# A change to a kernel

A Trainium2 kernel in raw Bass. Each change is traced through the code before it is run; then its result is given, and at the end why.

## The inputs

From the reference program:

~~~python
D_MODEL = 1024
BATCH = 1
SEQ = 512
DEPTH = 1
DEC_BATCH = 8
DEC_SEQ = 8
PAST_LEN = 1024
PAGE_SIZE = 128
N_HEADS = 16
N_KV_HEADS = 4
HEAD_DIM = D_MODEL // N_HEADS
GROUP = N_HEADS // N_KV_HEADS
WINDOW = 128
ATTN_BLOCK = WINDOW
D_ATTN = N_HEADS * HEAD_DIM
D_KV = N_KV_HEADS * HEAD_DIM
REC_HEADS = 8
REC_DK = 128
REC_DV = D_MODEL // REC_HEADS
D_REC_K = REC_HEADS * REC_DK
D_REC_V = REC_HEADS * REC_DV
REC_CHUNK = 64
D_FF = 4 * D_MODEL
N_MOD = 6
EPS = 1e-6
MASK_VALUE = -1e30
IN_SIZES = (D_ATTN, D_KV, D_KV, D_REC_K, D_REC_K, D_REC_V, D_REC_V, D_MODEL, D_MODEL)
IN_COLS = sum(IN_SIZES)
kernel_name = 'hybrid_swa_sink_alibi_hgrn2_adaln_step'
_drawn_inputs = setup_inputs
def setup_inputs(seed: int = 0) -> dict:
    key = jax.random.key(seed)
    ks = jax.random.split(key, 22)
    w_buf = min(WINDOW, PAST_LEN)
    def nrm(k, shape, scale):
        return jax.random.normal(k, shape, jnp.float32) * scale
    return {
        'x_prompt': nrm(ks[0], (BATCH, SEQ, D_MODEL), 1.0),
        'x_sample': nrm(ks[1], (DEC_BATCH, DEC_SEQ, D_MODEL), 1.0),
        'cache_win_k': nrm(ks[2], (DEPTH, DEC_BATCH, w_buf, N_KV_HEADS, HEAD_DIM), 1.0),
        'cache_win_v': nrm(ks[3], (DEPTH, DEC_BATCH, w_buf, N_KV_HEADS, HEAD_DIM), 1.0),
        'state_hgrn': nrm(ks[4], (DEPTH, DEC_BATCH, REC_HEADS, REC_DK, REC_DV), 0.3),
        'c_prompt': nrm(ks[5], (BATCH, D_MODEL), 1.0),
        'c_sample': nrm(ks[6], (DEC_BATCH, D_MODEL), 1.0),
        'norm_mix': 1.0 + nrm(ks[7], (DEPTH, D_MODEL), 0.02),
        'norm_mlp': 1.0 + nrm(ks[8], (DEPTH, D_MODEL), 0.02),
        'w_ada': nrm(ks[9], (DEPTH, D_MODEL, N_MOD * D_MODEL), 0.5 * D_MODEL ** -0.5),
        'b_ada': nrm(ks[10], (DEPTH, N_MOD * D_MODEL), 0.02),
        'w_in': nrm(ks[11], (DEPTH, D_MODEL, IN_COLS), D_MODEL ** -0.5),
        'attn_sinks': nrm(ks[12], (DEPTH, N_HEADS), 0.5),
        'hgrn_lb_logits': nrm(ks[13], (DEPTH, D_REC_K), 0.5),
        'hgrn_norm': 1.0 + nrm(ks[14], (DEPTH, D_REC_V), 0.02),
        'w_out': nrm(ks[15], (DEPTH, D_MODEL, D_MODEL), D_MODEL ** -0.5),
        'w_up': nrm(ks[16], (DEPTH, D_MODEL, D_FF), D_MODEL ** -0.5),
        'w_down': nrm(ks[17], (DEPTH, D_FF, D_MODEL), D_FF ** -0.5),
        'final_norm': 1.0 + nrm(ks[18], (D_MODEL,), 0.02),
    }
def setup_inputs(seed=0):
    import zlib
    import numpy as np
    out = dict(_drawn_inputs(seed))
    spreads = {}
    factors = {'state_hgrn': 8.0,
     'norm_mix': 2.82,
     'norm_mlp': 6.358,
     'attn_sinks': 29.853,
     'hgrn_norm': 8.0,
     'final_norm': 8.563}
    for name, (base, spread) in spreads.items():
        noise = np.random.default_rng([zlib.crc32(name.encode()), seed]).standard_normal(out[name].shape)
        drawn = base * np.exp(spread * noise) if base else spread * noise
        out[name] = __import__('jax').numpy.asarray(drawn.astype(out[name].dtype))
    for name, factor in factors.items():
        out[name] = (out[name] * factor).astype(out[name].dtype)
    return out
~~~

## The kernel

This version passes the check below. Parts that the changes do not touch are left out, as marked.

~~~python
import concourse.bass as bass
from concourse import mybir
from contextlib import ExitStack
F32 = mybir.dt.float32
F32R = mybir.dt.float32r
U8 = mybir.dt.uint8
ALU = mybir.AluOpType
ACT = mybir.ActivationFunctionType
AX = mybir.AxisListType
P = 128
DM = 1024
KT = DM // P
SEQ = 512
NB, NT = 8, 8
SMP = NB * NT
TOK = SEQ + SMP
HALF = TOK // 2
TT = SEQ // P
HEADS, KV, HD = 16, 4, 64
GRP = HEADS // KV
WIN = 128
RH = 8
DFF = 4 * DM
EPS = 1e-6
UC = 256
UW = KT * UC
NSEQ = 1 + NB
SEG = dict(q=0, k=1024, v=1280, rq=1536, rf=2560, ri=3584, rg=4608, ga=5632, gr=6656)
LEVELS = (64, 32, 16, 8, 4, 2, 1)
NL = len(LEVELS)
QSCALE = 0.5 * P ** -0.5
LEAST = 1e-19
VN = dict(mix=0, mlp=8, hgrn=16, fin=24, lb=32, bada=40)
NVEC = 88
def units():
    w_in = [("k", 0), ("v", 0)] + [("q", i) for i in range(4)]
    for p in (0, 1):
        w_in += [("rf", p), ("rq", p), ("ri", p)]
    w_in += [("ga", i) for i in range(4)]
    for p in (2, 3):
        w_in += [("rf", p), ("rq", p), ("ri", p)]
    for p in range(4):
        w_in += [("gr", p), ("rg", p)]
    out = [("ada", i) for p in range(4) for i in (p, p + 4)]
    rest = [("ada", i) for i in range(8, 20)]
    for u in w_in:
        out.append(u)
        if rest:
            out.append(rest.pop(0))
    out += [("out", i) for i in range(4)]
    out += [("ada", i) for i in range(20, 24)]
    out += [("up", 0), ("up", 1)]
    for g in range(1, 8):
        out += [("up", 2 * g), ("up", 2 * g + 1), ("dn", 2 * g - 2), ("dn", 2 * g - 1)]
    return out + [("dn", 14), ("dn", 15)]
UNITS = units()
NTILES = dict(ada=1, v=5, ri=5, dn=4)
READER = dict(ada="dve", k="act", v="act", q="act", rf="act", ri="act", ga="act", gr="act", up="act",
              rq="tanh", rg="tanh", out="dve", dn="dve")
CHUNKS = dict(ada=1, v=2, ri=2, dn=2)
SUMMED = 4
CG = 32
FRONT = 8
ADA = [u for u, x in enumerate(UNITS) if x[0] == "ada"]
LATE = [u for u, x in enumerate(UNITS) if x[0] == "ada" and x[1] >= 20]
MID = [u for u in ADA if u >= FRONT and u not in LATE]
RING = [u for u in range(FRONT, len(UNITS)) if u not in ADA]
SLOT = {u: n % 2 for n, u in enumerate(RING)}
BEFORE = {u: RING[n - 2] for n, u in enumerate(RING) if n >= 2}
AFTER = {u: RING[n + 2] for n, u in enumerate(RING) if n + 2 < len(RING)}
JOINT = (("k", 0), ("up", 0))
class Tile:
    def __init__(self, t, u, kind, i, n, split):
        self.t, self.u, self.kind, self.i, self.n, self.split = t, u, kind, i, n, split
        self.pair = t % 2 + (2 if u < FRONT else 0)
def tiles():
    out, split = [], 0
    for u, (kind, i) in enumerate(UNITS):
        for n in range(NTILES.get(kind, 2)):
            out.append(Tile(len(out), u, kind, i, n, split))
        split += kind != "ada"
    return out
TILES = tiles()
SPLITS = [u for u, (kind, _) in enumerate(UNITS) if kind != "ada"]
LAST = {u: max(x.t for x in TILES if x.u == u) for u in range(len(UNITS))}
TANH = [x.t for x in TILES if x.kind in ("rq", "ga", "gr", "rg")]
def count_read(t, reader):
    if reader == "tanh":
        return TANH.index(t) + 1
    return sum(READER[x.kind] == reader for x in TILES[:t + 1])
PREP, SAMP = 4, 4 + NB
STEPS = SAMP + (HEADS // 2) * TT
def prep_slots():
    for s in range(PREP):
        yield [("a_score", s), ("a_max", s)]
def attention_slots():
    for s in range(PREP, STEPS + 3):
        ev = []
        if s >= PREP + 3:
            ev += [("a_turn", s - 3), ("a_put", s - 3)]
        if PREP + 2 <= s < STEPS + 2:
            ev += [("a_value", s - 2), ("a_scale", s - 2)]
        if PREP + 1 <= s < STEPS + 1:
            ev += [("a_probs", s - 1), ("a_take", s - 1)]
        if s < STEPS:
            ev = [("a_score", s)] + ev + [("a_max", s), ("a_exp", s)]
        yield ev
    yield [("win", 0)]
def hgrn_slots(pair):
    first, second = 2 * pair, 2 * pair + 1
    def at(n):
        return divmod(n, NL)[0] + first, n % NL
    yield [("g_start", first), ("g_diff", first, 0), ("g_diff", first, 1), ("g_exp", first, 0), ("g_diff", first, 2),
           ("g_operands", first, 0), ("g_exp", first, 1)]
    yield []
    yield []
    for r in (first, second):
        if r == second:
            yield []
        for k in range(NL + 2):
            ev = []
            if k == 0:
                ev += [("g_diag", r)]
            if k < NL:
                n = (r - first) * NL + k
                if n + 1 < 2 * NL:
                    ev += [("g_operands", *at(n + 1))]
                ev += [("g_level", r, k)]
                if n + 2 < 2 * NL:
                    ev += [("g_exp", *at(n + 2))]
                if n + 3 < 2 * NL:
                    ev += [("g_diff", *at(n + 3))]
            if k == 0 and r == second:
                ev += [("g_scale", first)]
            if k == 1:
                ev += [("g_hats", r)]
            if k == 2:
                ev += [("g_products", r)]
            if k == 3:
                ev += [("g_keys", r)]
            if k == 4:
                ev += [("g_state", r)]
            if k in (5, 6):
                ev += [("g_sample", r, k - 5)]
            if k == NL:
                ev += [("g_out", r)]
                if r == first:
                    ev += [("g_start", second)]
            if k == NL + 1:
                ev += [("g_norm", r)]
                if r == second:
                    ev += [("g_scale", r)]
            yield ev
def walk():
# ... lines 155 to 162 stand in the diff
            [hgrn_slots(3), first["gr", 0], first["gr", 2]]]
    def slot(t):
        while work and work[0][1] <= t:
            ev = next(work[0][0], None)
            if ev is not None:
                return ev
            work.pop(0)
        return []
    yield ("front",)
    k_tile = TILES[first["k", 0]]
    pairs = FRONT // 2
    for p in range(pairs):
        for x in TILES[2 * p:2 * p + 2]:
            yield ("mm", x, 0)
            yield ("ada_part", x)
        if p == 0:
            yield ("hi", 0)
            yield ("lo", 0, 0)
        for x in TILES[2 * p:2 * p + 2]:
            yield ("ada_sum", x)
            yield ("evac", x)
        if p == 0:
            yield ("norm",)
            yield ("load", AFTER[SPLITS[0]])
            yield ("load_mid", MID[0])
            yield ("caches",)
        if p >= 1:
            yield ("modulate", 0, 2 * (p - 1))
        if p >= 2:
            yield ("mm", k_tile, p - 2)
    yield ("modulate", 0, 2 * (pairs - 1))
# ... lines 194 to 199 stand in the diff
            for ev in work.pop(0)[0]:
                yield from ev
        joint = (x.kind, x.i) in JOINT
        if pending and joint:
            yield ("ada_sum", pending)
            yield ("evac", pending)
            pending = None
        if x.kind == "ada" and x.i == 20:
            n = SPLITS.index(UNITS.index(("up", 1)))
            yield ("hi", n)
            for q in range(4):
                yield ("lo", n, q)
            yield ("load", AFTER[SPLITS[n]])
        if x.kind == "ada" and x.i == 21:
            yield ("finish_stats", 1)
        if x.kind == "up" and x.i == 0 and x.n == 0:
            for k in range(0, KT, 2):
                yield ("modulate", 1, k)
        if x.kind == "q" and x.n == 0 and x.i == 1:
            yield ("tables",)
        for c in range(CHUNKS.get(x.kind, 4)):
            if x is not k_tile or c == 3:
                yield ("mm", x, c)
            if pending and c == (0 if x.kind == "ada" else 2 if x.kind != "v" and x.kind != "ri" else 1):
                yield ("ada_sum", pending)
                yield ("evac", pending)
                pending = None
# ... lines 227 to 234 stand in the diff
                    yield ("hi", x.split + 1)
                yield ("lo", x.split + 1, at)
                if at == 3 and SPLITS[x.split + 1] in AFTER:
                    yield ("load", AFTER[SPLITS[x.split + 1]])
            yield from slot(x.t)
        if turning is not None:
            yield ("y_turn", turning)
        if x.kind == "ada":
            yield ("ada_part", x)
            pending = x
        else:
# ... lines 246 to 251 stand in the diff
                yield ("merge", x, 0)
                yield ("merge", x, 1)
                merging = None
        if x.u in MID[:-1]:
            yield ("load_mid", MID[MID.index(x.u) + 1])
        if x.kind == "q" and x.n == 1:
            yield ("q_blocks", x.i)
        if x.kind == "q" and x.n == 1 and x.i == 2:
            yield ("masks",)
        if x.kind == "out":
            yield ("stats", 1, 2 * x.i + x.n)
        if x.kind == "dn" and x.i >= 14:
            turning = 4 * (x.i - 14) + x.n
            yield ("stats", 2, turning)
    yield ("finish_stats", 2)
    yield ("y_turn", KT - 1)
    yield ("y_put", KT - 1)
    yield ("final",)
def program(nc, a, o):
    w_in, w_ada = a["w_in"][0], a["w_ada"][0]
    spill = nc.dram_tensor("residual", [P, KT * TOK], F32).ap()
    ctx = ExitStack()
    with ctx:
        def sb(name, shape, dt=F32, stack=ctx):
            return stack.enter_context(nc.sbuf_tensor(name, shape, dt))
        def sem(name):
            return ctx.enter_context(nc.semaphore(name))
        ident = sb("ident", [P, P])
        ones = sb("ones", [P, P])
        levels = sb("levels", [P, NL, HALF], U8)
        resets = sb("resets", [P, TOK], U8)
        own_seq = sb("own_seq", [SMP, NB])
        vec = sb("vec", [P, NVEC])
        mods = sb("mods", [P, 6 * KT, NSEQ])
        cT = sb("cT", [P, KT, CG])
        collect = sb("collect", [P, NSEQ])
        part = [sb(f"part{i}", [P, UC]) for i in range(2)]
        sink = sb("sink", [P, HEADS])
        sink_s = sb("sink_s", [P, 1])
        eps = sb("eps", [P, 1])
        lb = sb("lb", [P, KT])
        omlb = sb("omlb", [P, KT])
        nomlb = sb("nomlb", [P, KT])
        small = sb("small", [P, 4, 6, 2])
        tmp_s = sb("tmp_s", [P, SMP])
        rbt = sb("rbt", [P, TT + 1])
        rb = sb("rb", [P, TOK])
        tmp = [sb(f"tmp{i}", [P, TOK]) for i in range(4)]
        hR = sb("hR", [P, 2, KT * TOK + SMP], F32R)
        raw = [sb(f"raw{i}", [P, UW]) for i in range(2)]
        wR = [sb(f"wR{i}", [P, 2, UW], F32R) for i in range(2)]
        xT = sb("xT", [P, KT, TOK])
        attnT = xT
        def stage(*tensors):
            st, out = ExitStack(), []
            for name, shape in tensors:
                out.append(sb(name, shape, F32, st))
            st.close()
            return out
        ZS = [2 * TOK, 2 * TOK, 2 * TOK, 5 * UC]
        (xn, cn, cgate, vrow, *ada) = stage(
            ("xn", [P, TT + 1, DM]), ("cn", [NSEQ, DM]), ("cgate", [NSEQ, DM]), ("vrow", [NVEC, P]),
            *[(f"ada{i}", [P, UW]) for i in range(FRONT)])
        (xhat0,) = stage(("xhat0", [P, KT, TOK]))
        (Kc, levels_f, resets_f, _, KcT, Qblk, _, Vc, biasP, dist, pr0, pr1, probsT, qT, kT, V, biasS, osb, mid) = stage(
            ("Kc", [P, NB, KV * HD]), ("levels_f", [P, NL * HALF]), ("resets_f", [P, TOK]),
            ("gap0", [P, sum(ZS) - NB * KV * HD - NL * HALF - TOK]),
            ("KcT", [P, NB, 2, P]), ("Qblk", [P, 2, NB, P]), ("gap1", [P, sum(ZS) - 4 * NB * P]),
            ("Vc", [P, NB, KV * HD]), ("biasP", [P, 2, 2 * P]), ("dist", [P, 2, 2 * P]),
            ("pr0", [P, 512]), ("pr1", [P, 512]), ("probsT", [P, 512]),
            ("qT", [P, KT, TOK]), ("kT", [P, 2, TOK]), ("V", [P, TT + 1, KV * HD]), ("biasS", [P, P + 120]),
            ("osb", [P, P]), ("mid", [P, UW]))
        probs = [pr0, pr1]
        g_names = []
        for s in range(2):
            g_names += [(f"b{s}", [P, 2, TOK]), (f"kr{s}", [P, 2, TOK]), (f"qs{s}", [P, 2, TOK]), (f"rv{s}", [P, TT + 1, UC])]
        (b0, kr0, qs0, rv0, b1, kr1, qs1, rv1, orec, D0, D1, D2, qt0, qt1, kt0, kt1, att, kh, eb, qh, khT, S, S0, S1, vblk) = stage(
            *g_names, ("orec", [P, KT, TOK]), ("D0", [P, TOK]), ("D1", [P, TOK]), ("D2", [P, TOK]), ("qt0", [P, HALF]), ("qt1", [P, HALF]),
            ("kt0", [P, TOK + SMP]), ("kt1", [P, TOK + SMP]), ("att", [P, TOK]), ("kh", [P, TOK]), ("eb", [P, TOK]),
            ("qh", [P, TOK]), ("khT", [P, TT + 1, P]), ("S", [P, TT, P]), ("S0", [P, NB, P]), ("S1", [P, NB, P]), ("vblk", [SMP, NB, P]))
# ... lines 332 to 353 left out
        s_act_free = sem("s_act_free")
# ... lines 355 to 370 left out
        s_qb = sem("s_qb")
        s_score, s_max, s_neg, s_exp = sem("s_score"), sem("s_max"), sem("s_neg"), sem("s_exp")
        s_pt, s_ptc, s_pv, s_o, s_ot, s_otc = (sem(n) for n in ("s_pt", "s_ptc", "s_pv", "s_o", "s_ot", "s_otc"))
# ... lines 374 to 386 left out
        s_dve, s_act, s_pool = sem("s_dve"), sem("s_act"), sem("s_pool")
        def ordered(eng, own, start=None):
            seen = dict(start or {})
            def done(ins, s=None, by=1):
                s = own if s is None else s
# ... lines 392 to 416 left out
        def prompt_step(s):
            hp, n = divmod(s - SAMP, TT)
# ... lines 419 to 422 left out
        def _(sp):
# ... lines 424 to 426 left out
            def load(u):
# ... lines 428 to 432 left out
                if kind == "q":
                    d = raw[SLOT[u]][:].rearrange("p (k j g c) -> p k j g c", j=2, g=2, c=HD)
                    for j in range(2):
                        for g in range(2):
                            h = (2 * (i // 2) + g) * GRP + 2 * (i % 2) + j
                            sp.dma_start(d[:, :, j, g, :], w_in[:, h * HD:(h + 1) * HD].rearrange("(k p) c -> p k c", p=P)).then_inc(s, 16)
# ... lines 439 to 447 left out
                else:
                    at = SEG[kind] + i * UC
                    src = w_in[:, at:at + UC]
                sp.dma_start(dst, src.rearrange("(k p) c -> p k c", p=P)).then_inc(s, 16)
            def front_loads():
# ... lines 453 to 455 left out
                for u in range(FRONT):
                    at = UNITS[u][1] * UC
                    sp.dma_start(ada[u][:].rearrange("p (k c) -> p k c", c=UC),
# ... lines 459 to 482 left out
            for ev, *x in walk():
# ... lines 484 to 503 left out
                elif ev == "g_start":
                    r = x[0]
                    if r == 0:
                        sp.wait_ge(s_win, (2 + 2 * NB) * 16)
                        sp.wait_ge(s_otc, STEPS - PREP)
# ... lines 509 to 539 left out
        def _(pe):
# ... lines 541 to 579 left out
            def tile_part(x, c):
                b0_, b1_ = 2 * x.pair, 2 * x.pair + 1
                if c == 0:
# ... lines 583 to 586 left out
                    if x.kind == "ada" and x.u < FRONT:
# ... lines 588 to 590 left out
                    elif x.kind == "ada":
# ... lines 592 to 594 left out
                if x.kind == "ada":
                    w = ada[x.u] if x.u < FRONT else late[LATE.index(x.u)] if x.u in LATE else mid
# ... lines 597 to 601 left out
                if x.kind in ("v", "ri"):
# ... lines 603 to 655 left out
            def a_score(s):
                if s >= 1:
                    pe.wait_ge(s_max, s)
                if s < PREP:
# ... lines 660 to 667 left out
                if s < SAMP:
                    b = s - PREP
# ... lines 670 to 685 left out
            def a_probs(s):
                pe.wait_ge(s_exp, s - PREP + 1)
                if s > PREP:
                    pe.wait_ge(s_ptc, s - PREP)
                p = probs[s % 2]
                if s < SAMP:
# ... lines 692 to 698 left out
            def a_value(s):
                pe.wait_ge(s_ptc, s - PREP + 1)
                if s > PREP:
                    pe.wait_ge(s_o, s - PREP)
                if s < SAMP:
                    b = s - PREP
# ... lines 705 to 713 left out
            def a_turn(s):
                pe.wait_ge(s_o, s - PREP + 1)
                if s > PREP:
                    pe.wait_ge(s_otc, s - PREP)
                if s < SAMP:
# ... lines 719 to 729 left out
            def g_diag(r):
                k, q = KR[r // 2 % 2], QS[r // 2 % 2]
                pe.wait_ge(s_tused, TANH.index(LAST[UNITS.index(("rq", r // 2))]) + 1)
                pe.wait_ge(s_otc, STEPS - PREP)
# ... lines 734 to 841 left out
        def _(act):
# ... lines 843 to 892 left out
            def evac(x):
# ... lines 894 to 900 left out
                elif x.kind in ("v", "ri"):
# ... lines 902 to 904 left out
                elif x.kind == "rf":
# ... lines 906 to 916 left out
                elif x.kind in ("rq", "ga", "gr", "rg"):
# ... lines 918 to 921 left out
                    s = s_act_free if x.kind in ("ga", "gr") else s_tanh
# ... lines 923 to 930 left out
            def a_exp(s):
                q = s - PREP
                act.wait_ge(s_neg, q + 1)
                m, p = small[:, s % 4], probs[s % 2]
                if s < SAMP:
# ... lines 936 to 943 left out
            def a_take(s):
                act.wait_ge(s_pt, s - PREP + 1)
                if s > PREP:
                    act.wait_ge(s_pv, s - PREP)
                if s < SAMP:
# ... lines 949 to 953 left out
            def a_put(s):
                act.wait_ge(s_ot, s - PREP + 1)
                if s == PREP:
                    act.wait_ge(s_spill, 16)
                if s < SAMP:
                    b = s - PREP
# ... lines 960 to 962 left out
                    done(act.activation(attnT[HD:P, :, cols], src[:, :, 1, :], ACT.Copy), s_otc)
                    return
                hp, n, g, kts = prompt_step(s)
                done(act.activation(attnT[:, hp, n * P:(n + 1) * P], A[3][:, 0:P], ACT.Copy), s_otc)
# ... lines 967 to 1025 left out
        def _(dve):
# ... lines 1027 to 1055 left out
                done(dve.tensor_scalar(omlb[:], lb[:], -1.0, 1.0, ALU.mult, ALU.add))
                done(dve.tensor_scalar(nomlb[:], omlb[:], -1.0, None, ALU.mult))
                done(dve.tensor_tensor(collect[:], ident[:, 0:NSEQ], ident[:, CG:CG + NSEQ], ALU.add))
                for j in (2, 3):
                    done(dve.tensor_tensor(collect[:], collect[:], ident[:, j * CG:j * CG + NSEQ], ALU.add))
            def masks():
                dve.wait_ge(s_tables, 7 * 16)
                done(dve.tensor_copy(resets[:], resets_f[:]))
                done(dve.tensor_copy(levels[:].rearrange("p a b -> p (a b)"), levels_f[:]))
            def ada_part(x):
                n = ADA.index(x.u)
                if n >= 2:
                    dve.wait_ge(s_asum, n - 1)
                dve.wait_ge(s_mm, x.t + 1)
                done(dve.tensor_copy(part[n % 2][:], PS[:, 2 * x.pair, 0:UC]), s_part)
            def scale_vectors(n, k0):
                sc, g = (KT, VN["mix"]) if n == 0 else (4 * KT, VN["mlp"])
                v = mods[:, sc + k0:sc + k0 + 2, :]
                done(dve.scalar_tensor_tensor(v, v, 1.0, vec[:, g + k0:g + k0 + 2].unsqueeze(2).to_broadcast([P, 2, NSEQ]), ALU.add, ALU.mult), s_vec)
            def modulate(n, k0):
                sh, sc = (0, KT) if n == 0 else (3 * KT, 4 * KT)
                def normalise(k):
                    if k < KT:
                        done(dve.tensor_tensor(xhat[n][:, k, :], xT[:, k, :], rb[:], ALU.mult), s_xr)
                if n == 0:
                    scale_vectors(0, k0)
                if k0 == 0:
                    dve.wait_ge(s_rb, n + 1)
                    if n:
                        dve.wait_ge(s_state_out, 32 * RH)
                        dve.wait_ge(s_mm, max(x.t for x in TILES if x.kind == "rg") + 1)
                    normalise(0)
                    normalise(1)
                for k in (k0, k0 + 1):
                    if k >= 4:
                        dve.wait_ge(s_hlo, n * KT + k - 3)
                    hs = per_seq(tmp[k % 4][:, SEQ:TOK])
                    done(dve.tensor_tensor(hs, per_seq(xhat[n][:, k, SEQ:TOK]), mod_s(sc + k), ALU.mult))
                    done(dve.tensor_tensor(hs, hs, mod_s(sh + k), ALU.add), s_hs)
                    normalise(k + 2)
            def hi(n):
                u = SPLITS[n]
                dve.wait_ge(s_raw[SLOT[u]], raw_loads(u))
                if n >= 2:
                    dve.wait_ge(s_mm, LAST[SPLITS[n - 2]] + 1)
                done(dve.tensor_copy(wR[split_index(n)][:, 0, :], raw[SLOT[u]][:]), s_hi)
            def lo(n):
                w = wR[split_index(n)]
                done(dve.tensor_tensor(w[:, 1, :], raw[SLOT[SPLITS[n]]][:], w[:, 0, :].bitcast(F32), ALU.subtract), s_lo, 4)
            def residual(x, m, gate):
                b0_ = 2 * x.pair
                dve.wait_ge(s_mm, x.t + 1)
                cut = SEQ - HALF
                done(dve.scalar_tensor_tensor(xT[:, m, 0:HALF], PS[:, b0_, 0:HALF], mods[:, gate + m, 0:1], xT[:, m, 0:HALF], ALU.mult, ALU.add))
                done(dve.scalar_tensor_tensor(xT[:, m, HALF:SEQ], PS[:, b0_ + 1, 0:cut], mods[:, gate + m, 0:1], xT[:, m, HALF:SEQ], ALU.mult, ALU.add))
                done(dve.tensor_tensor(per_seq(tmp_s[:]), per_seq(PS[:, b0_ + 1, cut:HALF]), mod_s(gate + m), ALU.mult), s_dve_free)
                last = xT[:, m, SEQ:TOK]
                signal = x.kind == "out" or x.i >= 14
                done(dve.tensor_tensor(last, last, tmp_s[:], ALU.add), s_x2 if signal else None)
            def evac(x):
                if x.kind == "ada":
                    m = 2 * x.i
                    dve.wait_ge(s_asum, ADA.index(x.u) + 1)
                    done(dve.tensor_tensor(mods[:, m:m + 2, :], PS[:, 2 * x.pair + 1, 0:2 * NSEQ].rearrange("p (m c) -> p m c", c=NSEQ),
                                           vec[:, VN["bada"] + m:VN["bada"] + m + 2].unsqueeze(2).to_broadcast([P, 2, NSEQ]), ALU.add), s_dve_free)
                elif x.kind == "rf":
                    n, e = 2 * x.i + x.n, x.n
                    t = tmp[e]
                    dve.wait_ge(s_act_free, count_read(x.t, "act"))
                    done(dve.tensor_scalar(KR[x.i % 2][:, e, :], t[:], 1.0, nomlb[:, n:n + 1], ALU.subtract, ALU.mult))
                    done(dve.tensor_scalar(t[:], t[:], LEAST, None, ALU.max), s_clamp)
                elif x.kind in ("rq", "ga", "gr", "rg"):
                    n = seen["tanh"]
                    seen["tanh"] += 1
                    t = tmp[2 + n % 2]
                    if x.kind in ("ga", "gr"):
                        dve.wait_ge(s_act_free, count_read(x.t, "act"))
                    else:
                        dve.wait_ge(s_tanh, sum(TILES[y].kind in ("rq", "rg") for y in TANH[:n + 1]))
                    r = 2 * x.i + x.n
# ... lines 1136 to 1141 stand in the diff
                    else:
                        done(dve.scalar_tensor_tensor(halves(tmp[x.n][:]), halves(t[:]), 1.0, pair_of(x), ALU.add, ALU.mult), s_tused)
                elif x.kind == "up":
                    n = 2 * x.i + x.n
                    if n == 0:
                        dve.wait_ge(s_mm, max(y.t for y in TILES if y.kind == "out") + 1)
                    if n >= 8:
                        dve.wait_ge(s_mm, LAST[UNITS.index(("dn", 2 * (n // 4 - 2) + 1))] + 1)
                    dve.wait_ge(s_sq2, n + 1)
                    done(dve.tensor_copy(actR[:, act_tile(x), 0, :], tmp[n % 2][:]), s_ahi)
                elif x.kind == "out":
                    if x.i == 0 and x.n == 0:
                        dve.wait_ge(s_back, 16)
                    residual(x, 2 * x.i + x.n, 2 * KT)
                elif x.kind == "dn":
                    residual(x, 4 * (x.i % 2) + x.n, 5 * KT)
            def scan(i):
                for f in range(2):
                    dve.wait_ge(s_ln, 2 * i + f + 1)
                    done(dve.tensor_tensor_scan(B[i % 2][:, f, :], resets[:], tmp[f][:], 0.0, ALU.mult, ALU.add), s_scan)
            def q_blocks(i):
                if i == 0:
                    done(dve.memset(Qblk[:].rearrange("p a b c -> p (a b c)"), 0.0))
                dve.wait_ge(s_act_free, count_read(LAST[UNITS.index(("q", i))], "act"))
                for g in (i // 2 * 2, i // 2 * 2 + 1):
                    rows, T = slice((g % 2) * HD, (g % 2 + 1) * HD), g // 2
                    for j in (i % 2 * 2, i % 2 * 2 + 1):
                        c = g * GRP * NT + j * NT
                        src = per_seq(qT[rows, T * GRP + j, SEQ:TOK])
                        done(dve.tensor_copy(Qblk[rows, T, :, c:c + NT], src), s_qb)
            def a_max(s):
                dve.wait_ge(s_score, s + 1)
                if s < PREP:
                    done(dve.tensor_copy(KcT[:, 2 * s:2 * s + 2, :, :].rearrange("p b t w -> p (b t w)"), A[0]), s_max)
                    return
                if s - PREP >= 2:
                    dve.wait_ge(s_pt, s - PREP - 1)
                m, p = small[:, s % 4], probs[s % 2]
                if s < SAMP:
                    b = s - PREP
                    done(dve.tensor_tensor_reduce(p[:, 0:P], A[0][:, 0:P], biasS[:, 0:P], HD ** -0.5, sink_s[:, 0:1], ALU.add, ALU.max, m[:, 5, 0:1]))
                    new = biasS[:, P + 56 - b * NT:P + 56 - b * NT + SMP]
                    done(dve.tensor_tensor_reduce(p[:, P:P + SMP], A[0][:, P:P + SMP], new, HD ** -0.5, m[:, 5, 0:1], ALU.add, ALU.max, m[:, 0, 0:1]), s_max)
                    done(dve.tensor_tensor(m[:, 2, 0:1], sink_s[:, 0:1], m[:, 0, 0:1], ALU.subtract))
                    done(dve.tensor_scalar(m[:, 1, 0:1], m[:, 0, 0:1], -1.0, None, ALU.mult), s_neg)
                    return
                hp, n, g, kts = prompt_step(s)
                k0 = kts[0] * P
                if n == 0:
                    for e in range(2):
                        slope = 2.0 ** (-8.0 * (2 * hp + e + 1) / HEADS)
                        done(dve.scalar_tensor_tensor(biasP[:, e, :], dist[:, 0, :], -slope * HD ** 0.5, dist[:, 1, :], ALU.mult, ALU.add))
                for e in range(2):
                    cols = slice(e * 2 * P + k0, (e + 1) * 2 * P)
                    h = 2 * hp + e
                    done(dve.tensor_tensor_reduce(p[:, cols], A[0][:, cols], biasP[:, e, k0:2 * P], HD ** -0.5, sink[:, h:h + 1],
                                                  ALU.add, ALU.max, m[:, 0, e:e + 1]), s_max if e else None)
                done(dve.tensor_tensor(m[:, 2, :], sink[:, 2 * hp:2 * hp + 2], m[:, 0, :], ALU.subtract))
                done(dve.tensor_scalar(m[:, 1, :], m[:, 0, :], -1.0, None, ALU.mult), s_neg)
            def a_scale(s):
                m = small[:, s % 4]
                w = 1 if s < SAMP else 2
                dve.wait_ge(s_exp, s - PREP + 1)
                done(dve.tensor_tensor(m[:, 4, 0:w], m[:, 3, 0:w], m[:, 2, 0:w], ALU.add))
                done(dve.reciprocal(m[:, 4, 0:w], m[:, 4, 0:w]))
                dve.wait_ge(s_pv, s - PREP + 1)
                if s > PREP:
                    dve.wait_ge(s_ot, s - PREP)
                if s < SAMP:
                    for g in range(KV):
                        rows = slice(g * GRP * NT, (g + 1) * GRP * NT)
                        done(dve.tensor_scalar(osb[rows, 0:HD], A[2][rows, g * HD:(g + 1) * HD], m[rows, 4, 0:1], None, ALU.mult),
                             s_o if g == KV - 1 else None)
                    return
                done(dve.tensor_tensor(osb[:].rearrange("p (e d) -> p e d", e=2), A[2][:, 0:P].rearrange("p (e d) -> p e d", e=2),
                                       m[:, 4, :].unsqueeze(2).to_broadcast([P, 2, HD]), ALU.mult), s_o)
            def win():
                dve.wait_ge(s_score, STEPS + 1)
                dve.wait_ge(s_pt, STEPS - PREP)
                done(dve.tensor_copy(probs[0][:, 0:KV * HD], A[0][:, 0:KV * HD]), s_kw)
# ... lines 1222 to 1260 left out
            def g_products(r):
# ... lines 1262 to 1265 left out
                else:
                    dve.wait_ge(s_win, (2 + 2 * NB) * 16)
                    dve.wait_ge(s_otc, STEPS - PREP)
# ... lines 1269 to 1305 left out
            for ev, *x in walk():
# ... lines 1307 to 1321 left out
                elif ev == "scan":
                    scan(*x)
# ... lines 1324 to 1445 left out
_INS = ["x_prompt", "x_sample", "cache_win_k", "cache_win_v", "state_hgrn", "w_ada", "w_in", "attn_sinks", "w_out", "w_up", "w_down"]
# ... lines 1447 to 1468 left out
~~~

## The check

Each version is built for the chip and then run in the instruction-level simulator with its race detector on. The run must end, and the outputs must be finite and agree with the reference within bounds. A version can fail by a data race, a semaphore race, a deadlock, NaN or inf, wrong values, a read of memory that it has not written, or a refusal by the build. The simulator fills memory that was never written with NaN and refuses most reads of bytes that still belong to an earlier tile.

## Change 1, to the kernel above

~~~diff
--- before.py
+++ after.py
@@ -155,8 +155,8 @@
     first = {}
     for x in TILES:
         first.setdefault((x.kind, x.i), x.t)
-    work = [[prep_slots(), first["q", 0], first["rf", 0]],
-            [attention_slots(), first["rf", 0], first["ga", 0]],
+    work = [[prep_slots(), first["q", 0], first["rq", 0]],
+            [attention_slots(), first["rq", 0], first["ga", 1]],
             [hgrn_slots(0), first["ga", 0], first["rf", 2]],
             [hgrn_slots(1), first["ga", 0], first["rf", 3]],
             [hgrn_slots(2), first["rf", 3], first["gr", 0]],
@@ -194,6 +194,7 @@
     yield ("mm", k_tile, pairs - 2)
     pending = None
     merging = None
+    scanning = None
     turning = None
     for x in TILES[FRONT:]:
         while work and work[0][2] <= x.t:
@@ -227,8 +228,9 @@
             if merging and c in (0, 2):
                 yield ("merge", merging, c // 2)
                 merging = None if c else merging
-            if x.kind == "rq" and x.n == 0 and c == 0:
-                yield ("scan", x.i)
+            if scanning is not None and x.kind != "ada":
+                yield ("scan", scanning)
+                scanning = None
             at = x.n * CHUNKS.get(x.kind, 4) + c
             if at < 4 and (x.kind, x.i) != ("up", 0) and x.kind != "ada" and x.split + 1 < len(SPLITS):
                 if at == 0:
@@ -246,6 +248,8 @@
             yield ("evac", x)
         if turning is not None:
             yield ("y_put", turning)
+        if x.kind == "rf" and x.n == 1:
+            scanning = x.i
         if x.kind == "rg":
             merging = x
             if x.t == LAST[x.u] and x.i == 3:
@@ -1136,6 +1140,7 @@
                     if x.kind == "rq":
                         done(dve.scalar_tensor_tensor(halves(QS[x.i % 2][:, x.n, :]), halves(t[:]), 1.0, pair_of(x), ALU.add, ALU.mult), s_tused)
                     elif x.kind == "ga":
+                        dve.wait_ge(s_otc, SAMP - PREP + (r + 1) * TT)
                         done(dve.scalar_tensor_tensor(attnT[:, r, :], t[:], 1.0, attnT[:, r, :], ALU.add, ALU.mult), s_tused)
                     elif x.kind == "gr":
                         done(dve.scalar_tensor_tensor(orec[:, r, :], t[:], 1.0, orec[:, r, :], ALU.add, ALU.mult), s_tused)
~~~

### Trace

1. The hunks, in order.
- `work` in `walk()`: the latest tile for `prep_slots()` moves from rf 0 to rq 0. `attention_slots()` may start at rq 0 instead of rf 0, and its flush bound moves from ga 0 to ga 1. This touches A[0..3], KcT, Qblk, probs, attnT and the s_score to s_otc chain.
- A new Python variable, `scanning`.
- `("scan", i)` is emitted from `scanning`, no longer from the test on rq. It touches B, tmp[0], tmp[1] and s_scan.
- `scanning = x.i` is set after rf n=1.
- The DVE evacuation of ga gets `dve.wait_ge(s_otc, SAMP - PREP + (r + 1) * TT)`.

2. Prep window. `prep_slots()` yields 4 slots. It starts at q 0, which has 2 tiles of 4 chunks, so all four go out in its first tile. The fifth call gets None and pops the entry, and `slot` then sees attention's start not yet reached and returns []. The later bound is never met. KcT is still written, and Kc transposed, during q 0, long before rf 0 writes kr0 over Kc.

3. Attention length. STEPS = 12 + 8*4 = 44. The range 4..46 gives 43 slots, and `("win", 0)` makes 44. The `rest` list holds 12 ada units, and one follows each of the first 12 w_in units: k, v, q 0..3, rf 0, rq 0, ri 0, rf 1, rq 1, ri 1. Slots from rq 0 on are rq 0: 8, ada 1, ri 0: 5*2 = 10, ada 1, rf 1: 8, ada 1, rq 1: 8, ada 1, ri 1: 10, ada 1, a total of 49. Attention therefore ends 5 slots before ga 0, during ri 1. The next call pops it, and `hgrn_slots(0)` starts at ga 0 as before. The flush at ga 1 has nothing left to do.

4. Can the second hgrn set land on KcT or Qblk while sample steps still read them? One set is 3*1152 + 1280 = 4736 floats. KcT lies at 0..2048 of set 1 and Qblk at 2048..4096; b1 is 0..1152, kr1 1152..2304, qs1 2304..3456, rv1 3456..4736. Sample steps are 4..11, so `a_score(11)` is the 8th attention slot, inside rq 0. The first set 1 write is kr1 at rf 1, after 20 slots. The PE queue holds `a_score(11)` before the matmuls of rf 1.
The kr1 write waits `dve.wait_ge(s_act_free, count_read(x.t, "act"))`, whose reader evacuates the finished rf tile. The Trainium skill's TensorE page says matmuls start and complete in program order, so a finished rf 1 tile implies finished sample scores. The DVE has itself also passed `dve.wait_ge(s_score, s + 1)` for s = 11 in `a_max(11)`. b1 and qs1 follow on that DVE. rv1 is written for ri 1, after more than 30 slots. The exact ACT wait there is left out; if it is for the finished ri 1 tile, whose matmuls come behind `a_score(11)` in the PE queue, the same argument holds. This likely closes.

5. Set 0 (kr0, b0, qs0, rv0) covers Kc, levels_f and resets_f. The attention steps proper read KcT, Qblk, Vc, qT, kT and V, none of them in set 0. Moving them beside the rq 0 and ri 0 writes therefore makes no new overlap. `masks()` stays at q 2, before rf 0.

6. The orec region is Vc 2048 + biasP 512 + dist 512 + pr0, pr1, probsT 1536 = 4608 = KT*TOK, exactly. qT starts where D0 starts. Do the hgrn scratch writes come while attention reads? `g_start` is first emitted at ga 0, after win in every queue. The DVE's `win()` waits `s_score` to STEPS + 1 and `s_pt` to STEPS - PREP, so scores reading qT and kT have ended by then. `g_diag` and the SP's `g_start` wait `s_otc` to STEPS - PREP, and the SP also waits `s_win`. These waits are unchanged and refer to events still earlier in the walk.

7. Scan placement. `scanning` is set after tile rf n=1. The following ada tile fails `x.kind != "ada"`. The next other tile is rq n=0, where chunk 0 emits the scan and clears the variable. For pairs 2 and 3 no ada lies between and rq follows rf directly. The emission sits at the same line of the chunk body as the old one, after the merge branch. All four pairs get the same event at the same place: scan 0..3 once each, with the same `s_ln` counts 2*i+f+1. tmp[0] and tmp[1] keep their order with the next rf, and the event list is identical here.

8. The added wait. `r = 2 * x.i + x.n` is computed above the branch. For r = 0 it asks 8 + 4 = 12. Prompt steps of hp 0 are s = 12..15, and `a_put(15)` brings the count to 15 - 4 + 1 = 12. For r = 3 it asks 24; the last step is 27, whose count is 24. For r = 7 it asks 40 = STEPS - PREP, which `g_diag` already awaits. The eight sample puts, which write every head's sample columns, fall within the first 8. Each printed branch of `a_put` signals once. The three lines hidden in the sample branch cannot be checked, but the existing total of 40 fits one per step. The neighbours on DVE are the `s_act_free` wait and the in-place multiply of attnT, so the wait guards the right bytes.

9. Can that wait hang? All 40 puts are emitted before ga 0 (step 3). ACT's `a_put` needs `s_ot` from PE's `a_turn`, which needs `s_o` from DVE's `a_scale`; all come earlier in each queue. The DVE is past `a_scale(43)` when it reaches ga 0, so no cycle forms. s_otc counts upward, and its printed increments come only from ACT, so there is no second source.

10. Does delayed attention stall an earlier event? Tiles of rf 0 contain no attention events now. The printed waits of the rf evacuation are on `s_act_free` only, and the scan waits on `s_ln`. `a_put(4)` still waits `s_spill` 16 before overwriting xT, now later than before. The SP's `win` moves later but stays before `g_start`. The weight loads queued behind it serve later units, while what it awaits was fed by loads already issued in the walk. A wait in an omitted line on an attention count inside rf 0 would show here, but no printed line points to one.

11. PSUM. The tile pairs swing on `t % 2`, banks 0..3, once past the front. The names A[0..3] are unchanged, and hgrn work still starts only at ga 0, after all attention slots. No bank gains a new simultaneous user.

12. Weighing. The scan hunks change nothing in the event order. The window change delays attention by 9 slots yet keeps 5 slots before ga 0, and the new wait has exact, reachable counts. The riskiest new adjacency is kr1 over KcT at rf 1. It is closed by `dve.wait_ge(s_score, s + 1)` passed for step 11 some 12 slots earlier. The forecast is that this version passes, with the left-out evacuation lines as the remaining doubt.

Verdict before the run: it passes the check (chance of passing: 91 in 100).

### Result

The version passed the check.

## Why change 1 passed

A near version failed with a data race:

~~~text
RaceCondition: Single-core race (core 0)
READ(Qblk) without proper synchronization with prior op WRITE(kr1) which is DVE instruction #127, but this READ is only synchronized with DVE instructions through #124.
Prior Instruction I-11246 : DVE TensorScalarPtr wait:S[s_act_free]>=19 out=[dt.float32@kr1_set+576:[[1152, 128], [1, 576]]] in=[dt.float32@tmp1_set:[[576, 128], [1, 576]], 1, dt.float32@nomlb_set+3:[[8, 128], [1, 1]]] op0=AluOpType.subtract reverse0=False op1=AluOpType.mult reverse1=False apply_transpose=False is_tensor_scalar_addr=False is_scalar_tensor_tensor=False is_tensor_tensor_scan=False negate_second_output=False  update:S[s_dve]++1
[cut]
~~~

From that version to this one:

~~~diff
--- before.py
+++ after.py
@@ -35,5 +35,6 @@
 def units():
     w_in = [("k", 0), ("v", 0)] + [("q", i) for i in range(4)]
-    w_in += [("rf", 0), ("rf", 1), ("rq", 0), ("ri", 0), ("rq", 1), ("ri", 1)]
+    for p in (0, 1):
+        w_in += [("rf", p), ("rq", p), ("ri", p)]
     w_in += [("ga", i) for i in range(4)]
     for p in (2, 3):
~~~

The change starts `attention_slots()` at `first["rq", 0]`, so no sample score is emitted beside rf 0 any more. The danger is the second hgrn set, which overlays KcT and Qblk. By the `stage` shapes, Qblk takes floats 2048 to 4096 of that set and kr1 takes 1152 to 2304, so its e=1 half (1728 to 2304) reaches Qblk.

The loop `for p in (0, 1):` in `units()` keeps rq 0 before rf 1. The eight chunks of rq 0 emit `a_score(4)` to `a_score(11)`, the last readers of Qblk. Before evacuating rf 1, the DVE has passed `dve.wait_ge(s_score, s + 1)` for s = 11, so every sample score has finished when kr1 is written.

The near version differs only in `units()`: rf 0, rf 1, then rq 0. With attention starting at rq 0, both kr1 writes are emitted before any sample score. The message fits: I-11246 writes `kr1_set+576` with `nomlb_set+3`, which is rf 1, n=1, and the READ(Qblk) comes after it, synchronized only through DVE #124 while the write is #127. Ordering that read after the write would still give it overwritten operands (not run). The deciding rule, that shared bytes need the last read ordered before the overwrite, comes from the message and the code.

On a chip. No chip run of this version is shown, and a pass in the simulator leaves that open.

The trace in hindsight. The forecast was right. Step 4 decided it: it found the kr1 overlay on KcT and Qblk and closed it with the DVE's wait on `s_score` for s = 11. Step 12 is off in one number, "some 12 slots earlier": `a_max(11)` is in the 8th attention slot and the first kr1 evacuation follows rf 1's first tile, after 8 + 1 + 10 + 1 + 4 = 24 slots, so the gap is 16. The totals of 44 and 49 slots and the waits 12, 24 and 40 recount correctly. Steps 4, 8 and 10 left open the ACT wait for rv1, the three hidden lines of `a_put` and possible waits inside rf 0; the pass shows that none of them fails this check.

To carry over. When the first slot of interleaved work moves later in a walk whose buffers overlay one another, list each later-named tensor on the same bytes and check that its first write still comes after the last read, under the unit order actually in force.
